# A change to a kernel

A Trainium2 kernel in raw Bass. Each change is traced through the code before it is run; then its result is given, and at the end why.

## The inputs

From the reference program:

~~~python
D_MODEL = 1024
BATCH = 1
SEQ = 512
DEPTH = 2
EPS = 1e-6
CONV_WIDTH = 4
N_BRANCHES = 4
BRANCH_WIDTH = D_MODEL // 2
SSM_HEADS = 8
SSM_HEAD_DIM = BRANCH_WIDTH // SSM_HEADS
SSM_GROUPS = 2
SSM_STATE = 64
SSM_CHUNK = 64
SSM_XBC = BRANCH_WIDTH + 2 * SSM_GROUPS * SSM_STATE
GDN_HEADS = 4
GDN_HEAD_DIM = BRANCH_WIDTH // GDN_HEADS
GDN_CHUNK = 64
GLA_HEADS = 4
GLA_VAL_DIM = BRANCH_WIDTH // GLA_HEADS
GLA_KEY_DIM = GLA_VAL_DIM // 2
GLA_GATE_RANK = 16
GLA_GATE_TAU = 16.0
GLA_CHUNK = 16
LRU_BLOCKS = 8
LRU_BLOCK_DIM = BRANCH_WIDTH // LRU_BLOCKS
LRU_C = 8.0
PEER_HEADS = 8
PEER_N_KEYS = 128
PEER_N_EXPERTS = PEER_N_KEYS * PEER_N_KEYS
PEER_QUERY_DIM = 256
PEER_HALF_DIM = PEER_QUERY_DIM // 2
PEER_TOPK = 16
PEER_TOKEN_BLOCK = 128
D_IN = sum(IN_SIZES)
kernel_name = "hybrid_ssd_gdn_gla_rglru_peer_adaln"
~~~

The reference program's inputs, by name, type and shape:

~~~text
x: float32 [1, 512, 1024]
c: float32 [1, 1024]
w_ada: float32 [2, 1024, 6144]
b_ada: float32 [2, 6144]
norm_mix_w: float32 [2, 1024]
norm_ffn_w: float32 [2, 1024]
w_in: float32 [2, 1024, 10016]
ssm_conv_w: float32 [2, 4, 768]
ssm_conv_b: float32 [2, 768]
ssm_dt_bias: float32 [2, 8]
ssm_a_log: float32 [2, 8]
ssm_d: float32 [2, 8]
ssm_norm_w: float32 [2, 512]
gdn_conv_w: float32 [2, 4, 1536]
gdn_a_log: float32 [2, 4]
gdn_dt_bias: float32 [2, 4]
gdn_norm_w: float32 [2, 128]
gla_w_gate: float32 [2, 16, 256]
gla_b_gate: float32 [2, 256]
gla_norm_w: float32 [2, 128]
lru_conv_w: float32 [2, 4, 512]
lru_conv_b: float32 [2, 512]
lru_w_a: float32 [2, 8, 64, 64]
lru_b_a: float32 [2, 512]
lru_w_x: float32 [2, 8, 64, 64]
lru_b_x: float32 [2, 512]
lru_lambda: float32 [2, 512]
w_branch: float32 [2, 4, 512, 1024]
w_out: float32 [2, 1024, 1024]
peer_w_q: float32 [2, 1024, 2048]
peer_sub_keys: float32 [2, 8, 2, 128, 128]
peer_u: float32 [2, 16384, 1024]
peer_v: float32 [2, 16384, 1024]
final_norm_w: float32 [1024]
~~~

## The kernel

This version passes the check below. Parts that the changes do not touch are left out, as marked.

~~~python
from contextlib import ExitStack
import numpy as np
# ... lines 3 to 8 stand in the diff
AX = mybir.AxisListType
P = 128
DEPTH, D, T = 2, 1024, 512
KD = D // P
NC = T // P
WIDTH = D // 2
NW = WIDTH // P
EPS = 1e-6
SSM_H, SSM_P, SSM_G = 8, 64, 2
GDN_H, GLA_H, GLA_K = 4, 4, 64
NHEAD = SSM_H + GDN_H
GLA_TAU, LRU_C = 16.0, 8.0
RANK = 16
# ... lines 22 to 27 stand in the diff
N_ZT, N_MERGE = 16, 32
SMALL = 32
_V = [("b_ada", 48), ("nmix", 8), ("nffn", 8), ("taps", N_CONV * 4), ("cbias", N_CONV), ("gla_b", 2),
      ("lru_ba", 4), ("lru_bx", 4), ("lru_lam", 4), ("ssm_d", 4), ("ssm_nw", 4), ("gdn_nw", 1),
      ("gla_nw", 1), ("dt_bias", NHEAD), ("a_log", NHEAD)]
V, NV = {}, 0
for _n, _w in _V:
    V[_n] = (NV, NV + _w)
    NV += _w
LEVELS = [2, 4, 8, 16, 32, 64]
CONSTS = ["ident", "ones", "tri", "neg", "iota", "lv1"] + [f"lv{s}" for s in LEVELS]
# ... lines 39 to 46 stand in the diff
    c[:, 0:P] = np.eye(P)
    c[:, C_OFF["ones"]:][:, :P] = 1
    c[:, C_OFF["tri"]:][:, :P] = j <= i
    c[:, C_OFF["neg"]:][:, :P] = np.where(j <= i, 0, -1e30)
    c[:, C_OFF["iota"]:][:, :P] = i
    for s in [1] + LEVELS:
# ... lines 53 to 59 stand in the diff
    return c, sel.reshape(rows, rows * P)
def build(nc, a, out, debug=None):
    debug = debug or {}
    made, names, numbers = {}, [], []
    def S(name):
        if name not in made:
            made[name] = nc.alloc_semaphore(name, num=numbers.pop(0)) if numbers else nc.alloc_semaphore(name)
        return made[name]
    def clear_since(before):
        done = [n for n in made if n not in before]
        nums = sorted(made[n].num for n in done)
        assert nums == list(range(nums[0], nums[0] + len(nums)))
        nc.all_engine_barrier(sems_to_clear=range(nums[0], nums[-1] + 1))
        for n in done:
            nc.release_semaphore(made.pop(n))
# ... lines 75 to 81 stand in the diff
            names.append(name)
            return stack.enter_context(nc.sbuf_tensor(f"{name}_{len(names)}", shape, dt))
        bank = [ctx.enter_context(nc.psum_tensor(f"bank{i}", [P, T], F32)) for i in range(8)]
        xT = sb(ctx, "xT", [P, KD, T])
        cst = sb(ctx, "cst", [P, NCONST])
# ... lines 87 to 89 left out
        mod = sb(ctx, "mod", [P, 6 * KD])
        gain = sb(ctx, "gain", [P, 2 * KD])
# ... lines 92 to 94 left out
        def v(name, i=0, n=None):
            lo, hi = V[name]
            return vec[:, lo + i:(lo + i + n) if n else hi]
        eps = cst[:, C_EPS:C_EPS + 1]
        zero = cst[:, C_EPS + 1:C_EPS + 2]
        with nc.Block() as block:
            @block.sync
            def _(sp):
                for dst, src in ((xT[:], a["x"]), (cst[:], a["consts"]), (cact[:], a["c"]), (fnw[:], a["fnw"])):
                    sp.dma_start(dst, src).then_inc(S("start_loaded"), 16)
            @block.scalar
            def _(act):
# ... lines 107 to 113 stand in the diff
                def _(act):
                    for k in range(KD):
                        nc.scalar.activation(hT[:, k, :], xT[:, k, :], ACT.Square, bias=zero).then_inc(sq, 1)
                    act.wait_ge(mm, 1)
                    nc.scalar.activation(rinv[:], bank[0][:], ACT.Sqrt, bias=eps, scale=1.0 / D).then_inc(rt, 1)
                    for k in range(KD):
                        act.wait_ge(nm, k + 1)
                        if shift is None:
                            nc.scalar.activation(hT[:, k, :], hT[:, k, :], ACT.Identity, bias=zero,
                                                 scale=g[:, k:k + 1]).then_inc(dn, 1)
                        else:
                            nc.scalar.activation(hT[:, k, :], hT[:, k, :], ACT.Identity, bias=shift[:, k:k + 1],
                                                 scale=g[:, k:k + 1]).then_inc(dn, 1)
                    act.wait_ge(dn, KD)
                @block.tensor
                def _(pe):
                    for k in range(KD):
                        pe.wait_ge(sq, k + 1)
                        last = nc.tensor.matmul(bank[0][:], C("ones"), hT[:, k, :], start=k == 0, stop=k == KD - 1)
                    last.then_inc(mm, 1)
                @block.vector
                def _(dve):
                    dve.wait_ge(rt, 1)
                    nc.vector.reciprocal(rinv[:], rinv[:]).then_inc(rc, 1)
# ... lines 138 to 143 stand in the diff
                t = a[name]
                dims = " ".join(f"d{i}" for i in range(len(t.shape)))
                rest = dims[3:]
                return t[bass.ds(layer, 1)].rearrange(f"{dims} -> (d0 {rest.split(' ')[0]}) {' '.join(rest.split(' ')[1:])}")
            with ExitStack() as ph, nc.Block() as block:
# ... lines 149 to 151 left out
                def _(sp):
                    sp.sem_inc(S("ada_free"), 2)
                    sp.dma_start(vec[:], lay("vecs")).then_inc(S("vec_loaded"), 16)
# ... lines 155 to 161 left out
                def _(pe):
                    pe.sem_inc(S("ada_bank_free"), 2)
# ... lines 164 to 173 left out
                def _(dve):
                    dve.wait_ge(S("vec_loaded"), 16)
                    with dve.Fori(0, 6) as i:
                        for u in range(2):
                            dve.wait_ge(S("ada_mm"), 2 * i + u + 1)
                            nc.vector.tensor_tensor(mod[:, bass.ds(8 * i + 4 * u, 4)], bank[u][:, 0:4],
                                                    vec[:, bass.ds(8 * i + 4 * u, 4)], ALU.add).then_inc(S("ada_bank_free"), 1)
                            dve.wait_ge(S("ada_bank_free"), 2 * i + u + 3)
                            dve.sem_inc(S("ada_free"), 1)
                    for n, (sc, w) in enumerate(((1, "nmix"), (4, "nffn"))):
                        nc.vector.scalar_tensor_tensor(gain[:, n * KD:(n + 1) * KD], mod[:, sc * KD:(sc + 1) * KD], 1.0,
                                                       v(w), ALU.add, ALU.mult).then_inc(S("gain_done"), 1)
                    dve.wait_ge(S("gain_done"), 2)
            mix = ExitStack()
            hT = sb(mix, "hT", [P, KD, T])
# ... lines 189 to 194 left out
            with ExitStack() as ph, nc.Block() as block:
# ... lines 196 to 201 left out
                def _(sp):
                    sp.sem_inc(S("wc_free"), 2)
                    sp.sem_inc(S("wz_free"), 1)
                    sp.dma_start(wsm[:], lay("w_small")).then_inc(S("wsm_loaded"), 16)
# ... lines 206 to 278 left out
                def _(dve):
# ... lines 280 to 283 left out
                    first, bias = V["taps"][0], V["cbias"][0]
# ... lines 285 to 321 left out
                def _(sp):
                    sp.dma_start(sel[:], a["sel"]).then_inc(S("sel_loaded"), 16)
                    sp.wait_ge(S("sel_loaded"), 16)
# ... lines 325 to 456 left out
                    def _(pe):
                        pe.wait_ge(S(f"{tag}_normed"), NC)
                        for m in range(NW):
                            for c in range(NC):
                                last = nc.tensor.transpose(bank[m][:, c * P:(c + 1) * P], o[:, c, m * P:(m + 1) * P], C("ident"))
                            last.then_inc(S(f"{tag}_yt"), 1)
            clear_since(outside)
            with ExitStack() as ssd:
# ... lines 465 to 468 left out
                with ExitStack() as ph, nc.Block() as block:
# ... lines 470 to 478 left out
                    half = [slice(g * SSM_P, (g + 1) * SSM_P) for g in range(SSM_G)]
# ... lines 480 to 618 left out
                    def _(pe):
                        for n in range(8):
                            pe.wait_ge(S("qk_sq"), n + 1)
                            if n >= 2:
                                pe.wait_ge(S("qk_root"), n - 1)
                            nc.tensor.matmul(bank[n % 2][:], C("ones"), sq[n % 2][:], start=True, stop=True).then_inc(S("qk_ss"), 1)
# ... lines 625 to 654 left out
                    def _(act):
                        act_dt(act)
                        for h in range(GDN_H):
                            act.wait_ge(S("gdn_x1t"), h + 1)
                            nc.scalar.activation(X[:, h, :], bank[h][:], ACT.Copy).then_inc(S("gdn_x"), 1)
                        act.wait_ge(S("gdn_x"), GDN_H)
# ... lines 661 to 707 left out
                    def _(act):
                        for n in range(N_LV):
                            for h in range(GDN_H):
                                act.wait_ge(S("inv_y_mm"), GDN_H * n + h + 1)
                                if n:
                                    act.wait_ge(S("inv_x_mm"), GDN_H * (n - 1) + h + 1)
                                nc.scalar.activation(Y[:, h, :], bank[h][:], ACT.Copy).then_inc(S("inv_y"), 1)
# ... lines 715 to 856 left out
                    def _(pool):
                        nc.gpsimd.memset(gs[:], 0.0).then_inc(S("gla_zero"), 1)
                    @block.sync
                    def _(sp):
                        sp.dma_start(wg[:], lay("w_gate")).then_inc(S("wg_loaded"), 16)
# ... lines 862 to 976 left out
            with ExitStack() as ph, nc.Block() as block:
                wl = sb(ph, "wl", [P, 2, NW, P])
# ... lines 979 to 984 left out
                def _(pool):
                    nc.gpsimd.memset(wl[:], 0.0).then_inc(S("wl_zero"), 1)
                @block.sync
                def _(sp):
                    sp.wait_ge(S("wl_zero"), 1)
                    w = lay("w_lru")
                    for g in range(2):
                        for half in range(2):
                            r = slice(64 * half, 64 * half + 64)
                            sp.dma_start(wl[r, g, :, r], w[half, :, g]).then_inc(S("wl_loaded"), 16)
                @block.tensor
                def _(pe):
                    pe.wait_ge(S("wl_loaded"), 64)
                    for g in range(2):
                        for m in range(NW):
                            nc.tensor.matmul(bank[4 * g + m][:], wl[:, g, m, :], x4[:, m, :], start=True, stop=True).then_inc(S("lru_mm"), 1)
# ... lines 1001 to 1047 left out
            with ExitStack() as ph, nc.Block() as block:
# ... lines 1049 to 1052 left out
                acc = sb(ph, "acc", [P, T])
# ... lines 1054 to 1071 left out
                def _(pe):
                    pe.sem_inc(S("mg_bank_free"), 2)
# ... lines 1074 to 1085 left out
                    pe.sem_inc(S("out_bank_free"), 2)
# ... lines 1087 to 1094 left out
                def _(act):
                    act.sem_inc(S("sig_free"), 2)
                    with act.Fori(0, KD) as i:
                        for b in range(4):
                            u = b % 2
                            act.wait_ge(S("mg_mm"), 8 * i + 2 * b + 1)
                            act.wait_ge(S("sig_free"), 4 * i + b + 1)
                            nc.scalar.activation(sg[u][:], bank[u][:], ACT.Sigmoid, bias=zero).then_inc(S("sig_done"), 1)
                @block.vector
                def _(dve):
                    with dve.Fori(0, KD) as i:
                        for b in range(4):
# ... lines 1107 to 1109 left out
                            dst = acc[:] if b == 0 else mg[u][:]
                            nc.vector.tensor_tensor(dst, sg[u][:], bank[2 + u][:], ALU.mult).then_inc(S("mg_prod"), 1)
                            dve.wait_ge(S("mg_prod"), 4 * i + b + 1)
                            dve.sem_inc(S("mg_bank_free"), 1)
                            dve.sem_inc(S("sig_free"), 1)
                            dve.sem_inc(S("wm_free"), 1)
                            if b in (1, 2):
                                if b == 2:
                                    dve.wait_ge(S("mg_sum"), 2 * i + 1)
                                nc.vector.tensor_tensor(acc[:], acc[:], mg[u][:], ALU.add).then_inc(S("mg_sum"), 1)
                            if b == 3:
                                dve.wait_ge(S("mg_sum"), 2 * i + 2)
                                nc.vector.tensor_tensor(row(merged, i), acc[:], mg[u][:], ALU.add).then_inc(S("merged"), 1)
                                dve.wait_ge(S("merged"), i + 1)
                    with dve.Fori(0, KD // 2) as i:
                        for u in range(2):
                            dve.wait_ge(S("out_mm"), 2 * i + u + 1)
                            xt = row(xT, 2 * i + u)
                            nc.vector.scalar_tensor_tensor(xt, bank[4 + u][:], mod[:, bass.ds(2 * KD + 2 * i + u, 1)], xt, ALU.mult, ALU.add
                                                           ).then_inc(S("x_mixed"), 1)
                            dve.wait_ge(S("x_mixed"), 2 * i + u + 1)
                            dve.sem_inc(S("out_bank_free"), 1)
                            dve.sem_inc(S("wm_free"), 1)
# ... lines 1133 to 1146 stand in the diff
                    sp.sem_inc(S("wq_free"), 2)
                    sp.dma_start(keys[:], lay("keys")).then_inc(S("keys_loaded"), 16)
                    with sp.Fori(0, QT // 2) as i:
                        for u in range(2):
                            sp.wait_ge(S("wq_free"), 2 * i + u + 1)
# ... lines 1152 to 1176 stand in the diff
                    qs = sb(ph, "qs", [P, QT, P])
                    s = sb(ph, "s", [P, QT, KEYS])
                    top = sb(ph, "top", [P, QT, TOPK])
                    idx = sb(ph, "idx", [P, QT, TOPK], U32)
                    idf = sb(ph, "idf", [P, QT, TOPK])
# ... lines 1182 to 1185 left out
                    pf = sb(ph, "pf", [P, 2, PEER_H, TOPK])
                    chosen = sb(ph, "chosen", [P, 3, NHK])
# ... lines 1188 to 1238 stand in the diff
                            for m in range(n):
                                if tag == "key" and m % 4 == 0:
                                    dve.wait_ge(S("s_done"), m // 4 + 1)
# ... lines 1242 to 1256 left out
                        nc.vector.tensor_tensor(cand[:].rearrange("p h (k j) -> p h k j", k=TOPK), top[:, 0:QT:2, :].unsqueeze(3).to_broadcast(four),
                                                top[:, 1:QT:2, :].unsqueeze(2).to_broadcast(four), ALU.add).then_inc(S("cand_done"), 1)
# ... lines 1259 to 1265 left out
                        nc.vector.tensor_tensor(best[:], best[:], ssum[:].unsqueeze(2).to_broadcast(sh), ALU.subtract).then_inc(S("soft_x"), 1)
# ... lines 1267 to 1269 left out
                        nc.vector.tensor_reduce(ssum[:], best[:], AX.X, ALU.add).then_inc(S("soft_m"), 1)
# ... lines 1271 to 1277 left out
                        for n in range(2):
# ... lines 1279 to 1283 left out
                            nc.vector.tensor_tensor(eq, eq, idf[:, n:QT:2, :].unsqueeze(2).to_broadcast(four), ALU.mult).then_inc(S("pick"), 1)
# ... lines 1285 to 1288 left out
                        dve.sem_inc(S("hot_free"), 2)
                        with dve.Fori(0, P // 8) as i:
                            for w in range(2):
                                dve.wait_ge(S("g_bank_free"), 2 * i + w + 1)
                                for q in range(4):
                                    t = bass.ds(8 * i + 4 * w + q, 1)
                                    nc.vector.tensor_scalar(hot[:, 4 * w + q, 0, :], C("iota"), slots[:, 1, t], slots[:, 0, t],
                                                            ALU.is_equal, ALU.mult)
                                    last = nc.vector.tensor_scalar(hot[:, 4 * w + q, 1, :], C("iota"), slots[:, 2, t], None, ALU.is_equal)
# ... lines 1298 to 1378 stand in the diff
                    dve.wait_ge(S("x_ffn"), KD)
            peer.close()
            clear_since(outside)
        with ExitStack() as ph:
            hT = sb(ph, "yT", [P, KD, T])
            norm(hT, "nfin", fnw)
            with nc.Block() as block:
                @block.sync
                def _(sp):
                    sp.dma_start(out, hT[:]).then_inc(S("out_stored"), 16)
                    sp.wait_ge(S("out_stored"), 16)
def _tiles(w):
    L, d, n = w.shape
# ... lines 1392 to 1396 left out
def layout(i):
    L, B = DEPTH, WIDTH
# ... lines 1399 to 1413 left out
    return {
# ... lines 1415 to 1422 left out
        "w_merge": _tiles(merge).reshape(L, N_MERGE, P, KD * P),
        "w_gate": i["gla_w_gate"],
        "w_lru": np.stack([i["lru_w_a"], i["lru_w_x"]], 1).reshape(L, 2, 4, 2, 64, 64).transpose(0, 3, 4, 1, 2, 5),
        "w_branch": i["w_branch"].reshape(L, 4, NW, P, KD, P).transpose(0, 4, 1, 3, 2, 5).reshape(L, N_MERGE, P, NW * P),
# ... lines 1427 to 1433 stand in the diff
    import concourse.bacc as bacc
    from concourse.bass_utils import run_bass_kernel_spmd as run
# ... lines 1436 to 1444 left out
~~~

## The check

Each version is built for the chip and then run in the instruction-level simulator with its race detector on. The run must end, and the outputs must be finite and agree with the reference within bounds. A version can fail by a data race, a semaphore race, a deadlock, NaN or inf, wrong values, a read of memory that it has not written, or a refusal by the build. The simulator fills memory that was never written with NaN and refuses most reads of bytes that still belong to an earlier tile.

## Change 1, to the kernel above

~~~diff
--- before.py
+++ after.py
@@ -3,6 +3,7 @@
 import concourse.bass as bass
 from concourse import mybir
 F32 = mybir.dt.float32
+FR = mybir.dt.float32r
 U32 = mybir.dt.uint32
 ALU = mybir.AluOpType
 ACT = mybir.ActivationFunctionType
@@ -22,6 +23,11 @@
 PEER_H, KEYS, TOPK = 8, 128, 16
 NHK = PEER_H * TOPK
 QT = PEER_H * 2
+GT = 32
+NT = 4
+HEAD = KEYS // 2
+HT = HEAD // NC
+HPRE = HT // 2
 XBC, QKV, LRUX, GQK, LRUG = 6, 12, 4, 4, 4
 T_SSM, T_GDN, T_LRUX, T_GLAQ, T_LRUG = 0, 6, 18, 22, 26
 N_SILU, N_CONV, N_CH = 18, 22, 30
@@ -39,8 +45,7 @@
 C_OFF = {n: i * P for i, n in enumerate(CONSTS)}
 C_RESET = len(CONSTS) * P
 C_EPS = C_RESET + T
-C_J16 = C_EPS + 2
-NCONST = C_J16 + 256
+NCONST = C_EPS + 2
 def constants():
     j, i = np.arange(P)[:, None], np.arange(P)[None, :]
     c = np.zeros((P, NCONST), np.float32)
@@ -53,7 +58,6 @@
         c[:, C_OFF[f"lv{s}"]:][:, :P] = (i // (2 * s) == j // (2 * s)) & (i // s % 2 == 1) & (j // s % 2 == 0)
     c[:, C_RESET:C_RESET + T] = np.arange(T) % P != 0
     c[:, C_EPS] = EPS
-    c[:, C_J16:] = np.arange(256) % 16
     rows = 16
     sel = np.zeros((rows, rows, P), np.float32)
     sel[np.arange(rows), np.arange(rows)] = 1
@@ -75,7 +79,8 @@
         numbers[:] = sorted(numbers + nums)
     def row(t, i):
         return t[:, bass.ds(i, 1), :].rearrange("p a n -> p (a n)")
-    g_dram = nc.dram_tensor("routing", (P, KEYS, T), F32, kind="Internal").ap()
+    g_dram = nc.dram_tensor("routing", (P, T // GT, KEYS, GT), F32, kind="Internal").ap()
+    hid_dram = nc.dram_tensor("hidden", (HEAD, P, T), F32, kind="Internal").ap()
     ctx = ExitStack()
     with ctx:
         def sb(stack, name, shape, dt=F32):
@@ -107,7 +112,11 @@
                 act.wait_ge(S("start_loaded"), 64)
                 nc.scalar.activation(cact[:], cact[:], ACT.Silu, bias=zero).then_inc(S("c_silu"), 1)
                 act.wait_ge(S("c_silu"), 1)
-        def norm(hT, tag, g=None, shift=None):
+        def mm3(dst, w, x, start, stop):
+            nc.tensor.matmul(dst, w[0], x[0], start=start, stop=False)
+            nc.tensor.matmul(dst, w[0], x[1], start=False, stop=False)
+            return nc.tensor.matmul(dst, w[1], x[0], start=False, stop=stop)
+        def norm(hT, tag, g=None, shift=None, split=None):
             sq, ss, mm, rt, rc, nm, dn = (S(f"{tag}_{x}") for x in ("sq", "ss", "mm", "root", "rinv", "scaled", "done"))
             with nc.Block() as block:
                 @block.scalar
@@ -138,6 +147,15 @@
                     dve.wait_ge(rc, 1)
                     for k in range(KD):
                         nc.vector.tensor_tensor(hT[:, k, :], xT[:, k, :], rinv[:], ALU.mult).then_inc(nm, 1)
+                    if split:
+                        hi, lo = split
+                        for k in range(KD):
+                            dve.wait_ge(dn, k + 1)
+                            nc.vector.tensor_copy(hi[:, k, :], hT[:, k, :]).then_inc(S(f"{tag}_hi"), 1)
+                            dve.wait_ge(S(f"{tag}_hi"), k + 1)
+                            nc.vector.tensor_tensor(lo[:, k, :], hT[:, k, :], hi[:, k, :].bitcast(F32), ALU.subtract
+                                                    ).then_inc(S(f"{tag}_lo"), 1)
+                        dve.wait_ge(S(f"{tag}_lo"), KD)
         with nc.Fori(0, DEPTH) as layer:
             outside = set(made)
             def lay(name):
@@ -1133,14 +1151,17 @@
             mix.close()
             clear_since(outside)
             peer = ExitStack()
-            hT = sb(peer, "h2T", [P, KD, T])
-            norm(hT, "nffn", gain[:, KD:2 * KD], mod[:, 3 * KD:4 * KD])
+            h_hi, h_lo = sb(peer, "h2_hi", [P, KD, T], FR), sb(peer, "h2_lo", [P, KD, T], FR)
+            with ExitStack() as raw_h:
+                norm(sb(raw_h, "h2T", [P, KD, T]), "nffn", gain[:, KD:2 * KD], mod[:, 3 * KD:4 * KD], (h_hi, h_lo))
             route = ExitStack()
             qT = sb(route, "qT", [P, QT, T])
             keys = sb(route, "keys", [P, QT, KEYS])
-            stage = sb(route, "stage", [P, KEYS, P])
+            stage = sb(route, "stage", [P, 2, KEYS, GT])
             with ExitStack() as ph, nc.Block() as block:
                 wq = [sb(ph, f"wq{u}", [P, KD, P]) for u in range(2)]
+                wh = [sb(ph, f"wq_hi{u}", [P, KD, P], FR) for u in range(2)]
+                wl = [sb(ph, f"wq_lo{u}", [P, KD, P], FR) for u in range(2)]
                 w_q = lay("w_q")
                 @block.sync
                 def _(sp):
@@ -1152,25 +1173,44 @@
                             sp.dma_start(wq[u][:].rearrange("p k n -> p (k n)"),
                                          w_q[bass.ds(2 * i + u, 1)].rearrange("g p n -> (g p) n")).then_inc(S(f"wq_loaded{u}"), 16)
                     sp.wait_ge(S("keys_loaded"), 16)
-                    sp.sem_inc(S("stage_free"), 16)
+                    for u in range(2):
+                        sp.sem_inc(S(f"stage_stored{u}"), 16)
+                        sp.sem_inc(S(f"hid_stored{u}"), 16)
+                @block.scalar
+                def _(act):
+                    act.sem_inc(S("wq_split_free"), 2)
+                    with act.Fori(0, QT // 2) as i:
+                        for u in range(2):
+                            act.wait_ge(S(f"wq_loaded{u}"), 16 * i + 16)
+                            act.wait_ge(S("wq_split_free"), 2 * i + u + 1)
+                            nc.scalar.activation(wh[u][:], wq[u][:], ACT.Copy).then_inc(S("wq_hi"), 1)
+                @block.gpsimd
+                def _(pool):
+                    with pool.Fori(0, QT // 2) as i:
+                        for u in range(2):
+                            pool.wait_ge(S("wq_hi"), 2 * i + u + 1)
+                            nc.gpsimd.tensor_tensor(wl[u][:], wq[u][:], wh[u][:].bitcast(F32), ALU.subtract).then_inc(S("wq_lo"), 1)
+                            pool.wait_ge(S("wq_lo"), 2 * i + u + 1)
+                            pool.sem_inc(S("wq_free"), 1)
                 @block.tensor
                 def _(pe):
                     pe.sem_inc(S("q_bank_free"), 2)
                     with pe.Fori(0, QT // 2) as i:
                         for u in range(2):
-                            pe.wait_ge(S(f"wq_loaded{u}"), 16 * i + 16)
+                            pe.wait_ge(S("wq_lo"), 2 * i + u + 1)
                             pe.wait_ge(S("q_bank_free"), 2 * i + u + 1)
                             for k in range(KD):
-                                last = nc.tensor.matmul(bank[u][:], wq[u][:, k, :], hT[:, k, :], start=k == 0, stop=k == KD - 1)
+                                last = mm3(bank[u][:], (wh[u][:, k, :], wl[u][:, k, :]), (h_hi[:, k, :], h_lo[:, k, :]),
+                                           k == 0, k == KD - 1)
                             last.then_inc(S("q_mm"), 1)
-                @block.scalar
-                def _(act):
-                    with act.Fori(0, QT // 2) as i:
-                        for u in range(2):
-                            act.wait_ge(S("q_mm"), 2 * i + u + 1)
-                            nc.scalar.activation(row(qT, 2 * i + u), bank[u][:], ACT.Copy).then_inc(S("q_bank_free"), 1)
-                            act.wait_ge(S("q_bank_free"), 2 * i + u + 3)
-                            act.sem_inc(S("wq_free"), 1)
+                @block.vector
+                def _(dve):
+                    with dve.Fori(0, QT // 2) as i:
+                        for u in range(2):
+                            dve.wait_ge(S("q_mm"), 2 * i + u + 1)
+                            dve.sem_inc(S("wq_split_free"), 1)
+                            nc.vector.tensor_copy(row(qT, 2 * i + u), bank[u][:]).then_inc(S("q_bank_free"), 1)
+                    dve.wait_ge(S("q_bank_free"), QT + 2)
             with nc.Fori(0, NC) as tt:
                 before = set(made)
                 with ExitStack() as ph, nc.Block() as block:
@@ -1188,51 +1228,116 @@
                     ssum = sb(ph, "ssum", [P, PEER_H])
                     slots = sb(ph, "slots", [P, 3, P])
                     hot = sb(ph, "hot", [P, 8, 2, P])
+                    ub = [sb(ph, f"ub{u}", [P, KD, P]) for u in range(2)]
+                    u_hi = [sb(ph, f"u_hi{u}", [P, KD, P], FR) for u in range(2)]
+                    u_lo = [sb(ph, f"u_lo{u}", [P, KD, P], FR) for u in range(2)]
+                    hid = [sb(ph, f"hid{u}", [P, T]) for u in range(2)]
+                    hbank = (bank[5], bank[3])
+                    u_d = lay("u")
                     eq = s[:].rearrange("p a n -> p (a n)").rearrange("p (h k j) -> p h k j", h=PEER_H, k=TOPK)
                     four = [P, PEER_H, TOPK, TOPK]
                     NEG = -3.0e38
                     @block.tensor
                     def _(pe):
+                        def hidden(e, u, ks):
+                            if ks[0] == 0:
+                                pe.wait_ge(S("u_lo"), e + 1)
+                                pe.wait_ge(S("hid_bank_free"), e + 1)
+                            for k in ks:
+                                last = mm3(hbank[u][:], (u_hi[u][:, k, :], u_lo[u][:, k, :]), (h_hi[:, k, :], h_lo[:, k, :]),
+                                           k == 0, k == KD - 1)
+                            if ks[-1] == KD - 1:
+                                last.then_inc(S("hid_mm"), 1)
+                        pe.sem_inc(S("hid_bank_free"), 2)
                         pe.wait_ge(S("qs_done"), 1)
                         for n in range(QT):
                             last = nc.tensor.matmul(bank[n // 4][:, n % 4 * P:(n % 4 + 1) * P], qs[:, n, :], keys[:, n, :],
                                                     start=True, stop=True)
                             if n % 4 == 3:
                                 last.then_inc(S("s_mm"), 1)
+                        pe.wait_ge(S("s_done"), 4)
+                        with pe.Fori(0, HPRE // 2) as i:
+                            for u in range(2):
+                                hidden(2 * i + u, u, range(KD))
                         for n in range(3):
                             pe.wait_ge(S("chosen_done"), n + 1)
                             last = nc.tensor.transpose(bank[4][:, n * P:(n + 1) * P], chosen[:, n, :], C("ident"))
                         last.then_inc(S("slots_t"), 1)
                         pe.sem_inc(S("g_bank_free"), 2)
-                        with pe.Fori(0, P // 8) as i:
-                            for w in range(2):
-                                pe.wait_ge(S("hot_ready"), 2 * i + w + 1)
-                                pe.wait_ge(S("g_bank_free"), 2 * i + w + 1)
-                                for q in range(4):
-                                    last = nc.tensor.matmul(bank[6 + w][:, q * P:(q + 1) * P], hot[:, 4 * w + q, 0, :], hot[:, 4 * w + q, 1, :],
+                        with pe.Fori(0, P // GT) as j:
+                            for q in range(GT // 4):
+                                pe.wait_ge(S("hot_ready"), GT // 4 * j + q + 1)
+                                pe.wait_ge(S("g_bank_free"), GT // 4 * j + q + 1)
+                                for n in range(4):
+                                    r = 4 * (q % 2) + n
+                                    last = nc.tensor.matmul(bank[6 + q % 2][:, n * P:(n + 1) * P], hot[:, r, 0, :], hot[:, r, 1, :],
                                                             start=True, stop=True)
                                 last.then_inc(S("g_mm"), 1)
+                                hidden(HPRE + 2 * j + q // 4, q // 4, range(q % 4 * 2, q % 4 * 2 + 2))
                     @block.scalar
                     def _(act):
+                        def u_high(e, u):
+                            act.wait_ge(S(f"u_loaded{u}"), 16 * (e // 2) + 16)
+                            nc.scalar.activation(u_hi[u][:], ub[u][:], ACT.Copy).then_inc(S("u_hi"), 1)
+                        def gelu(e, u):
+                            act.wait_ge(S("hid_mm"), e + 1)
+                            act.wait_ge(S(f"hid_stored{u}"), 16 * (HT // 2) * tt + 16 * (e // 2) + 16)
+                            nc.scalar.activation(hid[u][:], hbank[u][:], ACT.Gelu_apprx_tanh, bias=zero).then_inc(S("hid_bank_free"), 1)
+                        def store(e, u):
+                            act.wait_ge(S("hid_bank_free"), e + 3)
+                            act.dma_start(hid_dram[bass.ds(HT * tt + e, 1)].rearrange("g p t -> (g p) t"), hid[u][:]
+                                          ).then_inc(S(f"hid_stored{u}"), 16)
                         nc.scalar.activation(qs[:], qT[:, :, bass.ds(tt * P, P)], ACT.Copy).then_inc(S("qs_done"), 1)
                         for b in range(4):
                             act.wait_ge(S("s_mm"), b + 1)
                             nc.scalar.activation(s[:, 4 * b:4 * b + 4, :].rearrange("p a n -> p (a n)"), bank[b][:], ACT.Copy
                                                  ).then_inc(S("s_done"), 1)
+                        for e in range(2):
+                            u_high(e, e % 2)
+                        for e in range(HPRE):
+                            gelu(e, e % 2)
+                            u_high(e + 2, e % 2)
+                            store(e, e % 2)
                         act.wait_ge(S("soft_x"), 1)
                         nc.scalar.activation(best[:], best[:], ACT.Exp, bias=zero).then_inc(S("soft_e"), 1)
                         act.wait_ge(S("slots_t"), 1)
                         nc.scalar.activation(slots[:].rearrange("p a n -> p (a n)"), bank[4][:, 0:3 * P], ACT.Copy).then_inc(S("slots_done"), 1)
-                        act.wait_ge(S("stage_free"), 16 * tt + 16)
-                        with act.Fori(0, P // 8) as i:
-                            for w in range(2):
-                                act.wait_ge(S("g_mm"), 2 * i + w + 1)
-                                nc.scalar.activation(stage[:, :, bass.ds(8 * i + 4 * w, 4)],
-                                                     bank[6 + w][:].rearrange("p (q n) -> p n q", q=4), ACT.Copy).then_inc(S("g_bank_free"), 1)
+                        for j in range(P // GT):
+                            act.wait_ge(S(f"stage_stored{j % 2}"), 16 * (P // GT // 2) * tt + 16 * (j // 2) + 16)
+                            for q in range(GT // 4):
+                                act.wait_ge(S("g_mm"), GT // 4 * j + q + 1)
+                                nc.scalar.activation(stage[:, j % 2, :, 4 * q:4 * q + 4],
+                                                     bank[6 + q % 2][:].rearrange("p (q n) -> p n q", q=4), ACT.Copy).then_inc(S("g_bank_free"), 1)
+                                if q % 4 == 3:
+                                    e = HPRE + 2 * j + q // 4
+                                    gelu(e, e % 2)
+                                    if e + 2 < HT:
+                                        u_high(e + 2, e % 2)
+                                    store(e, e % 2)
+                    @block.gpsimd
+                    def _(pool):
+                        with pool.Fori(0, HT // 2) as i:
+                            for u in range(2):
+                                pool.wait_ge(S("u_hi"), 2 * i + u + 1)
+                                nc.gpsimd.tensor_tensor(u_lo[u][:], ub[u][:], u_hi[u][:].bitcast(F32), ALU.subtract).then_inc(S("u_lo"), 1)
+                                pool.wait_ge(S("u_lo"), 2 * i + u + 1)
+                                pool.sem_inc(S("u_free"), 1)
                     @block.sync
                     def _(sp):
-                        sp.wait_ge(S("g_bank_free"), P // 4 + 2)
-                        sp.dma_start(g_dram[:, :, bass.ds(tt * P, P)], stage[:]).then_inc(S("stage_free"), 16)
+                        def load(e, u):
+                            sp.wait_ge(S("u_free"), e + 1)
+                            sp.dma_start(ub[u][:].rearrange("p k n -> p (k n)"),
+                                         u_d[bass.ds(HT * tt + e, 1)].rearrange("g p n -> (g p) n")).then_inc(S(f"u_loaded{u}"), 16)
+                        sp.sem_inc(S("u_free"), 2)
+                        with sp.Fori(0, HPRE // 2 + 2) as i:
+                            for u in range(2):
+                                load(2 * i + u, u)
+                        for j in range(P // GT):
+                            sp.wait_ge(S("g_bank_free"), GT // 4 * (j + 1) + 2)
+                            sp.dma_start(g_dram[:, bass.ds(P // GT * tt + j, 1)].rearrange("p b e t -> p (b e t)"),
+                                         stage[:, j % 2].rearrange("p e t -> p (e t)")).then_inc(S(f"stage_stored{j % 2}"), 16)
+                            for e in range(HPRE + 4 + 2 * j, min(HPRE + 6 + 2 * j, HT)):
+                                load(e, e % 2)
                     @block.vector
                     def _(dve):
                         def top16(src, n, vals, where, tag):
@@ -1298,81 +1403,207 @@
                                 last.then_inc(S("hot_ready"), 1)
                 clear_since(before)
             route.close()
-            NT = 4
+            turns, v_d = HEAD // NT, a["v"][bass.ds(layer, 1)].rearrange("l i g n -> (l i) g n")
+            acc = sb(peer, "acc", [P, KD, T])
+            def values(dve, n, w, g, a_hi, a_lo):
+                w = w.rearrange("p (b t) -> p b t", t=GT)
+                a_hi, a_lo = (x.rearrange("p (b t) -> p b t", t=GT) for x in (a_hi, a_lo))
+                nc.vector.tensor_tensor(w, w, g, ALU.mult).then_inc(S("act_prod"), 1)
+                dve.wait_ge(S("act_prod"), n + 1)
+                nc.vector.tensor_copy(a_hi, w).then_inc(S("act_hi"), 1)
+                dve.wait_ge(S("act_hi"), n + 1)
+                nc.vector.tensor_tensor(a_lo, w, a_hi.bitcast(F32), ALU.subtract).then_inc(S("act_lo"), 1)
+            before = set(made)
+            with ExitStack() as ph, nc.Block() as block:
+                vb = sb(ph, "vb", [P, NT, D])
+                v_hi = [sb(ph, f"v_hi{u}", [P, NT, D], FR) for u in range(2)]
+                v_lo = [sb(ph, f"v_lo{u}", [P, NT, D], FR) for u in range(2)]
+                gb = sb(ph, "gb", [P, T // GT, NT, GT])
+                hb = sb(ph, "hb", [P, NT, T])
+                a_hi = [sb(ph, f"a_hi{u}", [P, NT, T], FR) for u in range(2)]
+                a_lo = [sb(ph, f"a_lo{u}", [P, NT, T], FR) for u in range(2)]
+                @block.sync
+                def _(sp):
+                    for name in ("v_free", "in_free"):
+                        sp.sem_inc(S(name), 1)
+                    for u in range(2):
+                        sp.wait_ge(S(f"stage_stored{u}"), 16 * (T // GT // 2) + 16)
+                        sp.wait_ge(S(f"hid_stored{u}"), 16 * (HEAD // 2) + 16)
+                    sp.sem_inc(S("stores_done"), 1)
+                    with sp.Fori(0, turns) as i:
+                        sp.wait_ge(S("v_free"), i + 1)
+                        sp.dma_start(vb[:].rearrange("p a n -> p (a n)"), v_d[:, bass.ds(i, 1), :].rearrange("p g n -> p (g n)")
+                                     ).then_inc(S("v_loaded"), 16)
+                        sp.wait_ge(S("in_free"), i + 1)
+                        sp.dma_start(gb[:], g_dram[:, :, bass.ds(NT * i, NT), :]).then_inc(S("in_loaded"), 16)
+                        sp.dma_start(hb[:], hid_dram[bass.ds(NT * i, NT)].rearrange("g p t -> p g t")).then_inc(S("in_loaded"), 16)
+                @block.scalar
+                def _(act):
+                    act.sem_inc(S("v_split_free"), 2)
+                    with act.Fori(0, turns // 2) as i:
+                        for u in range(2):
+                            act.wait_ge(S("v_loaded"), 16 * (2 * i + u) + 16)
+                            act.wait_ge(S("v_split_free"), 2 * i + u + 1)
+                            for e in range(NT):
+                                nc.scalar.activation(v_hi[u][:, e, :], vb[:, e, :], ACT.Copy).then_inc(S("v_hi"), 1)
+                @block.tensor
+                def _(pe):
+                    pe.sem_inc(S("acc_bank_free"), KD)
+                    with pe.Fori(0, turns // 2) as i:
+                        for u in range(2):
+                            n = 2 * i + u
+                            for half in range(2):
+                                for e in range(NT):
+                                    if half == 0:
+                                        pe.wait_ge(S("v_lo"), NT * n + e + 1)
+                                        pe.wait_ge(S("act_lo"), NT * n + e + 1)
+                                    for m in range(4):
+                                        d = 4 * half + m
+                                        if e == 0:
+                                            pe.wait_ge(S("acc_bank_free"), KD * n + d + 1)
+                                        dd = slice(d * P, (d + 1) * P)
+                                        last = mm3(bank[d][:], (v_hi[u][:, e, dd], v_lo[u][:, e, dd]), (a_hi[u][:, e, :], a_lo[u][:, e, :]),
+                                                   e == 0, e == NT - 1)
+                                        if e == NT - 1:
+                                            last.then_inc(S("out_tile"), 1)
+                @block.vector
+                def _(dve):
+                    def prepare(n, u):
+                        for e in range(NT):
+                            dve.wait_ge(S("v_hi"), NT * n + e + 1)
+                            nc.vector.tensor_tensor(v_lo[u][:, e, :], vb[:, e, :], v_hi[u][:, e, :].bitcast(F32), ALU.subtract
+                                                    ).then_inc(S("v_lo"), 1)
+                        dve.wait_ge(S("v_lo"), NT * n + NT)
+                        dve.sem_inc(S("v_free"), 1)
+                        dve.wait_ge(S("in_loaded"), 32 * n + 32)
+                        for e in range(NT):
+                            values(dve, NT * n + e, hb[:, e, :], gb[:, :, e, :], a_hi[u][:, e, :], a_lo[u][:, e, :])
+                        dve.wait_ge(S("act_lo"), NT * n + NT)
+                        dve.sem_inc(S("in_free"), 1)
+                    def add(n):
+                        for d in range(KD):
+                            dve.wait_ge(S("out_tile"), KD * n + d + 1)
+                            if d == KD - 1:
+                                dve.sem_inc(S("v_split_free"), 1)
+                            nc.vector.tensor_tensor(acc[:, d, :], acc[:, d, :], bank[d][:], ALU.add).then_inc(S("acc_bank_free"), 1)
+                        dve.wait_ge(S("acc_bank_free"), KD * (n + 2))
+                    dve.wait_ge(S("stores_done"), 1)
+                    nc.vector.memset(acc[:], 0.0).then_inc(S("acc_zero"), 1)
+                    dve.wait_ge(S("acc_zero"), 1)
+                    prepare(0, 0)
+                    with dve.Fori(0, turns // 2 - 1) as i:
+                        prepare(2 * i + 1, 1)
+                        add(2 * i)
+                        prepare(2 * i + 2, 0)
+                        add(2 * i + 1)
+                    prepare(turns - 1, 1)
+                    add(turns - 2)
+                    add(turns - 1)
+            clear_since(before)
             with ExitStack() as ph, nc.Block() as block:
                 ub = sb(ph, "ub", [P, NT, KD, P])
                 vb = sb(ph, "vb", [P, NT, D])
-                gb = sb(ph, "gb", [P, NT, T])
-                act_w = sb(ph, "act_w", [P, NT, T])
-                acc = sb(ph, "acc", [P, KD, T])
-                u_d, v_d = lay("u"), a["v"][bass.ds(layer, 1)].rearrange("l i g n -> (l i) g n")
-                turns = KEYS // NT
+                u_hi, u_lo = sb(ph, "u_hi", [P, NT, KD, P], FR), sb(ph, "u_lo", [P, NT, KD, P], FR)
+                v_hi, v_lo = sb(ph, "v_hi", [P, NT, D], FR), sb(ph, "v_lo", [P, NT, D], FR)
+                gb = sb(ph, "gb", [P, T // GT, NT, GT])
+                act_w = sb(ph, "act_w", [P, 2, T])
+                a_hi, a_lo = sb(ph, "a_hi", [P, NT, T], FR), sb(ph, "a_lo", [P, NT, T], FR)
+                u_d = lay("u")
                 @block.sync
                 def _(sp):
                     for name in ("u_free", "v_free", "gb_free"):
                         sp.sem_inc(S(name), 1)
-                    sp.wait_ge(S("stage_free"), 16 * (NC + 1))
                     with sp.Fori(0, turns) as i:
                         sp.wait_ge(S("u_free"), i + 1)
-                        sp.dma_start(ub[:].rearrange("p a k n -> p (a k n)"), u_d[bass.ds(i, 1)].rearrange("g p n -> (g p) n")
+                        sp.dma_start(ub[:].rearrange("p a k n -> p a (k n)"), u_d[bass.ds(HEAD + NT * i, NT)].rearrange("g p n -> p g n")
                                      ).then_inc(S("u_loaded"), 16)
+                        sp.wait_ge(S("v_free"), i + 1)
+                        sp.dma_start(vb[:].rearrange("p a n -> p (a n)"), v_d[:, bass.ds(turns + i, 1), :].rearrange("p g n -> p (g n)")
+                                     ).then_inc(S("v_loaded"), 16)
                         sp.wait_ge(S("gb_free"), i + 1)
-                        sp.dma_start(gb[:], g_dram[:, bass.ds(NT * i, NT), :]).then_inc(S("gb_loaded"), 16)
-                        sp.wait_ge(S("v_free"), i + 1)
-                        sp.dma_start(vb[:].rearrange("p a n -> p (a n)"), v_d[:, bass.ds(i, 1), :].rearrange("p g n -> p (g n)")
-                                     ).then_inc(S("v_loaded"), 16)
+                        sp.dma_start(gb[:], g_dram[:, :, bass.ds(HEAD + NT * i, NT), :]).then_inc(S("gb_loaded"), 16)
                 @block.tensor
                 def _(pe):
                     pe.sem_inc(S("hid_bank_free"), 2)
                     pe.sem_inc(S("acc_bank_free"), 4)
                     with pe.Fori(0, turns) as i:
-                        pe.wait_ge(S("u_loaded"), 16 * i + 16)
                         for e in range(NT):
+                            pe.wait_ge(S("u_lo"), NT * i + e + 1)
                             pe.wait_ge(S("hid_bank_free"), NT * i + e + 1)
                             for k in range(KD):
-                                last = nc.tensor.matmul(bank[e % 2][:], ub[:, e, k, :], hT[:, k, :], start=k == 0, stop=k == KD - 1)
+                                last = mm3(bank[e % 2][:], (u_hi[:, e, k, :], u_lo[:, e, k, :]), (h_hi[:, k, :], h_lo[:, k, :]),
+                                           k == 0, k == KD - 1)
                             last.then_inc(S("hid_mm"), 1)
-                        pe.wait_ge(S("v_loaded"), 16 * i + 16)
                         for half in range(2):
                             for e in range(NT):
                                 if half == 0:
-                                    pe.wait_ge(S("act_ready"), NT * i + e + 1)
+                                    pe.wait_ge(S("v_lo"), NT * i + e + 1)
+                                    pe.wait_ge(S("act_lo"), NT * i + e + 1)
                                 for m in range(4):
                                     d = 4 * half + m
                                     if e == 0:
                                         pe.wait_ge(S("acc_bank_free"), KD * i + d + 1)
-                                    last = nc.tensor.matmul(bank[2 + m][:], vb[:, e, d * P:(d + 1) * P], act_w[:, e, :],
-                                                            start=e == 0, stop=e == NT - 1)
+                                    dd = slice(d * P, (d + 1) * P)
+                                    last = mm3(bank[2 + m][:], (v_hi[:, e, dd], v_lo[:, e, dd]), (a_hi[:, e, :], a_lo[:, e, :]),
+                                               e == 0, e == NT - 1)
                                     if e == NT - 1:
                                         last.then_inc(S("out_tile"), 1)
                 @block.scalar
                 def _(act):
-                    act.sem_inc(S("act_free"), 1)
-                    with act.Fori(0, turns) as i:
-                        act.wait_ge(S("act_free"), i + 1)
+                    def u_high(i):
+                        act.wait_ge(S("u_loaded"), 16 * i + 16)
+                        for e in range(NT):
+                            nc.scalar.activation(u_hi[:, e], ub[:, e], ACT.Copy).then_inc(S("u_hi"), 1)
+                    def turn(i, last=False):
+                        act.wait_ge(S("v_loaded"), 16 * i + 16)
+                        act.wait_ge(S("v_split_free"), i + 1)
+                        for e in range(NT):
+                            nc.scalar.activation(v_hi[:, e, :], vb[:, e, :], ACT.Copy).then_inc(S("v_hi"), 1)
                         for e in range(NT):
                             act.wait_ge(S("hid_mm"), NT * i + e + 1)
-                            nc.scalar.activation(act_w[:, e, :], bank[e % 2][:], ACT.Gelu_apprx_tanh, bias=zero).then_inc(S("hid_bank_free"), 1)
-                        act.wait_ge(S("hid_bank_free"), NT * i + NT + 2)
-                        act.sem_inc(S("u_free"), 1)
+                            act.wait_ge(S("act_free"), NT * i + e + 1)
+                            nc.scalar.activation(act_w[:, e % 2, :], bank[e % 2][:], ACT.Gelu_apprx_tanh, bias=zero).then_inc(S("hid_bank_free"), 1)
+                        if not last:
+                            u_high(i + 1)
+                    act.sem_inc(S("v_split_free"), 1)
+                    u_high(0)
+                    with act.Fori(0, turns - 1) as i:
+                        turn(i)
+                    turn(turns - 1, True)
                 @block.vector
                 def _(dve):
-                    dve.wait_ge(S("stage_free"), 16 * (NC + 1))
-                    nc.vector.memset(acc[:], 0.0).then_inc(S("acc_zero"), 1)
-                    dve.wait_ge(S("acc_zero"), 1)
-                    with dve.Fori(0, turns) as i:
+                    def u_low(i):
+                        for e in range(NT):
+                            dve.wait_ge(S("u_hi"), NT * i + e + 1)
+                            nc.vector.tensor_tensor(u_lo[:, e], ub[:, e], u_hi[:, e].bitcast(F32), ALU.subtract).then_inc(S("u_lo"), 1)
+                        dve.wait_ge(S("u_lo"), NT * i + NT)
+                        dve.sem_inc(S("u_free"), 1)
+                    def turn(i, last=False):
+                        for e in range(NT):
+                            dve.wait_ge(S("v_hi"), NT * i + e + 1)
+                            nc.vector.tensor_tensor(v_lo[:, e, :], vb[:, e, :], v_hi[:, e, :].bitcast(F32), ALU.subtract).then_inc(S("v_lo"), 1)
+                        dve.wait_ge(S("v_lo"), NT * i + NT)
+                        dve.sem_inc(S("v_free"), 1)
                         dve.wait_ge(S("gb_loaded"), 16 * i + 16)
                         for e in range(NT):
                             dve.wait_ge(S("hid_bank_free"), NT * i + e + 3)
-                            nc.vector.tensor_tensor(act_w[:, e, :], act_w[:, e, :], gb[:, e, :], ALU.mult).then_inc(S("act_ready"), 1)
-                        dve.wait_ge(S("act_ready"), NT * i + NT)
+                            values(dve, NT * i + e, act_w[:, e % 2, :], gb[:, :, e, :], a_hi[:, e, :], a_lo[:, e, :])
+                            dve.wait_ge(S("act_lo"), NT * i + e + 1)
+                            dve.sem_inc(S("act_free"), 1)
                         dve.sem_inc(S("gb_free"), 1)
+                        if not last:
+                            u_low(i + 1)
                         for d in range(KD):
                             dve.wait_ge(S("out_tile"), KD * i + d + 1)
+                            if d == KD - 1:
+                                dve.sem_inc(S("v_split_free"), 1)
                             nc.vector.tensor_tensor(acc[:, d, :], acc[:, d, :], bank[2 + d % 4][:], ALU.add).then_inc(S("acc_bank_free"), 1)
                         dve.wait_ge(S("acc_bank_free"), KD * i + KD + 4)
-                        dve.sem_inc(S("v_free"), 1)
-                        dve.sem_inc(S("act_free"), 1)
+                    dve.sem_inc(S("act_free"), 2)
+                    u_low(0)
+                    with dve.Fori(0, turns - 1) as i:
+                        turn(i)
+                    turn(turns - 1, True)
                     for d in range(KD):
                         nc.vector.scalar_tensor_tensor(xT[:, d, :], acc[:, d, :], mod[:, 5 * KD + d:5 * KD + d + 1], xT[:, d, :],
                                                        ALU.mult, ALU.add).then_inc(S("x_ffn"), 1)
@@ -1427,7 +1658,7 @@
         "w_out": _tiles(i["w_out"]).reshape(L, KD, P, KD * P),
         "w_q": _tiles(i["peer_w_q"]).reshape(L, QT, P, KD * P),
         "keys": i["peer_sub_keys"].reshape(L, QT, KEYS, P).transpose(0, 3, 1, 2),
-        "u": i["peer_u"].reshape(L, KEYS, KEYS // 4, 4, KD, P).transpose(0, 2, 5, 3, 4, 1).reshape(L, KEYS // 4, P, 4 * KD * P),
+        "u": i["peer_u"].reshape(L, KEYS, KEYS, KD, P).transpose(0, 2, 4, 3, 1).reshape(L, KEYS, P, KD * P),
         "v": i["peer_v"].reshape(L, KEYS, KEYS // 4, 4 * D),
     }
 def kernel(**inputs):
~~~

### Trace

1. The diff in order.
- Header: adds FR, GT=32, NT=4, HEAD=64, HT=16, HPRE=8; drops C_J16 (256 columns of `cst`).
- DRAM: `g_dram` becomes [P,16,KEYS,32]; `hid_dram` [64,P,512] is new.
- `mm3` is new; `norm` gains a split into hi and lo.
- Query block: wh/wl, semaphores wq_hi, wq_lo, wq_split_free; evacuation moves to Vector.
- Routing block: ub, u_hi, u_lo, hid, banks 5 and 3, semaphores u_*, hid_*, stage_stored0/1, hid_stored0/1.
- New head block over eight banks; rewritten tail block; `u` layout.

2. Split norm. Does `hi` read hT early? `dve.wait_ge(dn, k + 1)` follows the ScalarE write, and `lo` waits `_hi` k+1. The last wait is `_lo` 8. The raw h2T closes after that block, so qT may take its bytes. Ordered.

3. `mm3` has one start on the first of its three matmuls and only when the caller passes it; stop is on the third. For k=0..7 that is one start in 24 matmuls per bank. The Trainium skill's PSUM page says a second first_mm in the same bank would lose a partial sum; does an open group share a bank? Hidden groups use 5 and 3 while routing groups use 6 and 7. The head block keeps four open groups in four banks. No sharing.

4. Query block. wq_split_free starts at 2 and Vector adds one after q_mm. Trip 0: ACT writes wh0 at 1, Pool writes wl0 on wq_hi 1, PE starts on wq_lo 1. Index 2 needs wq_split_free 3, hence q_mm 1: PE is finished with wh0, wl0. wq_free 3 comes after wq_lo 1, which itself follows the hi copy, so both readers of wq0 are done. The last index 15 needs 16 = 2+14. Vector closes on q_bank_free 18 = 2+16.

5. Routing block, bank 3. It holds scores for n=12..15. Could hidden(1) overwrite them? `pe.wait_ge(S("s_done"), 4)` puts every score copy before. Bank 4 is for transposes only. Clean.

6. u buffers. Index e=2: load waits u_free 3, that is u_lo 1 done; u_high(2) follows gelu(0), which waited hid_mm 1, so PE has read u_hi0 and u_lo0. u_lo(2) waits u_hi 3. hid_bank_free starts at 2, so bank 5 for e=2 waits 3 = gelu(0). `store` waits e+3, exactly its own gelu.

7. Does SP deadlock, since loads and stage stores share its queue? The first loop issues e=0..11. Load 11 needs u_free 12, u_lo 9; u_high(9) comes after gelu(7) in ACT's early loop, before routing. At j=0 SP waits g_bank_free 10, eight stage copies; ACT needs u_high(10) midway, already loaded. Then loads 12 and 13; j=1 needs u_high(12) midway, issued by then. j=1 gives 14 and 15; j=2 and 3 give empty ranges. ACT at j=2 wants stage_stored0 at 32tt+32, SP's j=0 store. No cycle.

8. PE index: group 8j+q, 32 in all, matching Vector's 2i+w. Its r=4(q%2)+n matches 4w+q. Hidden e=8+2j+q//4, parity q//4; k runs 0,1 … 6,7 over q%4, so start and hid_mm fall once. Token 32j+4q+n goes to stage column 4q+n, block 4tt+j. Consistent.

9. Counts across tt. hid_stored gains 8 stores per u per tt; gelu waits 128tt+16(e//2)+16. For tt=3, e=14: 512, reached when store 12 ends (16+16·31). The final waits are 528 and 144 = 16+16·8. These semaphores are made in the query block, before `before`, so the inner clear leaves them alone. One store per semaphore is in flight, so the skill's DMA page warning about shared counts does not bite.

10. Do later buffers overwrite hid or stage while stores fly? SP waits all four, then `stores_done`; Vector waits it before the acc memset, and the first loads follow on SP. ACT and PE wait on those loads or on Vector. Closed.

11. Head block, turns=16. prepare(2,0) rewrites a_hi[0], v_lo[0] after add(0), which waited out_tile 8. ACT's v_hi[0] for turn 2 needs v_split_free 3, given at d=7 of add(0). PE turn 1, d=0 needs acc_bank_free 9, the first add. Loop i=0..6 prepares through 14 and adds through 13; prepare(15), add(14), add(15) finish. in_loaded is taken only at 32n+32, both DMAs whole. hb is multiplied in place and act_prod is waited before the copy. acc turn to turn: wait 8(n+2).

12. Tail. act_free starts at 2; act_w[0] for e=2 waits 3, after Vector's act_lo 1. u_high(i+1) follows all four hid_mm of i. Next u load needs u_free i+2, from u_low(i). a_hi for i+1 follows out_tile 8i+8. Bank 2 for d=4 waits 5, the add of d=0, which needs only half 0. At the last turn u_high and u_low are skipped together. No cycle found.

13. Layouts: u is now [key2, P, KD·key1]; tail index 64+4i; v index 16+i. Both name key2=64+4i+e. gb block b, column t matches `(b t)` on w. Good.

14. Space. Head block: buffers 131072, h_hi/h_lo/acc 49152, xT 16384, cst 8200, vec 880, mod and gain 256, rinv 2048 and two vectors near 64: about 208056 against about 208 KiB. Some allocations are in left-out lines, so it fits on what is printed, with about 4.8 KB free. Routing: route 73728, h pair 32768, printed temporaries 60448, base about 27800, plus cand and best near 10 KB: under the limit.

15. Legality: FR tiles are written by ScalarE, VectorE and GpSimd in SBUF; GpSimd touches no PSUM. Moving width is 512. C_J16 use in left-out lines cannot be seen; no printed line uses it.

16. Forecast: no fault survives. The riskiest new access is the reuse of hid and stage space by the head block, closed by SP's four store waits, which come before `stores_done` and before its first loads. Remaining doubt is space and builder rules for float32r. A pass is expected.

Verdict before the run: it passes the check (chance of passing: 77 in 100).

### Result

The version passed the check.

## Why change 1 passed

A near version failed with a semaphore race:

~~~text
SemaphoreRace: Activation (I-4152) waits for semaphore $116 hid_stored >= 48, which can be met by Activation (I-4132) (incremented it to 48) and also by Activation (I-4147) (incremented it to 64): on hardware the wait may pass after either.
~~~

From that version to this one (the hunks that bear on the fault; 2 others are left out):

~~~diff
--- before.py
+++ after.py
@@ -1174,6 +1174,7 @@
                                          w_q[bass.ds(2 * i + u, 1)].rearrange("g p n -> (g p) n")).then_inc(S(f"wq_loaded{u}"), 16)
                     sp.wait_ge(S("keys_loaded"), 16)
-                    sp.sem_inc(S("stage_stored"), 32)
-                    sp.sem_inc(S("hid_stored"), 32)
+                    for u in range(2):
+                        sp.sem_inc(S(f"stage_stored{u}"), 16)
+                        sp.sem_inc(S(f"hid_stored{u}"), 16)
                 @block.scalar
                 def _(act):
@@ -1281,10 +1282,10 @@
                         def gelu(e, u):
                             act.wait_ge(S("hid_mm"), e + 1)
-                            act.wait_ge(S("hid_stored"), 16 * HT * tt + 16 * e + 16)
+                            act.wait_ge(S(f"hid_stored{u}"), 16 * (HT // 2) * tt + 16 * (e // 2) + 16)
                             nc.scalar.activation(hid[u][:], hbank[u][:], ACT.Gelu_apprx_tanh, bias=zero).then_inc(S("hid_bank_free"), 1)
                         def store(e, u):
                             act.wait_ge(S("hid_bank_free"), e + 3)
                             act.dma_start(hid_dram[bass.ds(HT * tt + e, 1)].rearrange("g p t -> (g p) t"), hid[u][:]
-                                          ).then_inc(S("hid_stored"), 16)
+                                          ).then_inc(S(f"hid_stored{u}"), 16)
                         nc.scalar.activation(qs[:], qT[:, :, bass.ds(tt * P, P)], ACT.Copy).then_inc(S("qs_done"), 1)
                         for b in range(4):
@@ -1426,6 +1427,7 @@
                     for name in ("v_free", "in_free"):
                         sp.sem_inc(S(name), 1)
-                    sp.wait_ge(S("stage_stored"), 16 * T // GT + 32)
-                    sp.wait_ge(S("hid_stored"), 16 * HEAD + 32)
+                    for u in range(2):
+                        sp.wait_ge(S(f"stage_stored{u}"), 16 * (T // GT // 2) + 16)
+                        sp.wait_ge(S(f"hid_stored{u}"), 16 * (HEAD // 2) + 16)
                     sp.sem_inc(S("stores_done"), 1)
                     with sp.Fori(0, turns) as i:
~~~

The riskiest place is the reuse of `hid[u]`. ScalarE's order is `gelu(0)`, `store(0)`, `gelu(1)`, `store(1)`, `gelu(2)`, so two stores can be in flight when ScalarE reaches the wait in `gelu(2)`, which guards the rewrite of `hid[0]`.

The near version counted both stores on one `hid_stored`, preset to 32. `gelu(2)` waited 16·2 + 16 = 48. Store 0 raises the count to 48 and store 1 to 64, the values in the message. I-4132, I-4147 and I-4152 are therefore likely store 0, store 1 and `gelu(2)`.

The message shows the race: the increment of store 1, which the wait does not count, is ordered neither after the wait nor after the increment of store 0, which it counts. The Trainium skill's DMA page gives the hardware reason: the engines of a DMA finish independently, so a later DMA's partial increments can fill an earlier one's count, and each in-flight slot needs its own semaphore. On a chip `hid[0]` could then be rewritten while store 0 still reads it (not run).

Here `hid_stored{u}` starts at 16 and `gelu(2)` waits for 32 on `hid_stored0`, which only store 0 can supply. Store 2 on that semaphore is issued after that wait, so one store per semaphore is in flight. The final waits, 16·32 + 16 = 528 for each u, cover all 64 stores.

The trace in hindsight. The forecast was right. Step 9 decided it: "One store per semaphore is in flight", with the warning about shared counts, is what separates this version from the near one.

Step 7, "Load 11 needs u_free 12, u_lo 9", is false as a count: `u_free` starts at 2, so 12 needs `u_lo` 10, item index 9. The conclusion stands.

Step 14, "vec 880", is false: the `_V` widths sum to 222, or 888 bytes, so its head total is 208064.

Step 14 also rested on left-out allocations and a guessed size for `cand` and `best`; step 15 left `C_J16` uses open. The pass settles space, the float32r builder rules and `C_J16` for the checker. Step 16 chose `stores_done` as riskiest; the near run points to the per-parity wait in `gelu`.

To carry over. When a change double-buffers DMA stores, list the stores that can be in flight at each wait; if two add to the waited semaphore, check whether the later one could meet the count meant for the earlier.
